# A change to a kernel

A Trainium2 kernel in raw Bass. Each change is traced through the code before it is run; then its result is given, and at the end why.

## The inputs

From the reference program:

~~~python
D_MODEL = 1024
BATCH = 1
SEQ = 1024
DEPTH = 1
CONV_WIDTH = D_MODEL // 2
RWKV_WIDTH = D_MODEL - CONV_WIDTH
RWKV_HEAD = 64
RWKV_HEADS = RWKV_WIDTH // RWKV_HEAD
CONV_K = 31
DECAY_LORA = 64
A_LORA = 64
GATE_LORA = 160
D_FF = 2816
FFN_CONV_K = 3
N_RWKV_IN = 3 * RWKV_WIDTH + DECAY_LORA + A_LORA + GATE_LORA
N_IN = 2 * CONV_WIDTH + N_RWKV_IN
RWKV_SPLITS = (RWKV_WIDTH, 2 * RWKV_WIDTH, 3 * RWKV_WIDTH,
               3 * RWKV_WIDTH + DECAY_LORA, 3 * RWKV_WIDTH + DECAY_LORA + A_LORA)
RMS_EPS = 1e-6
LN_EPS = 1e-5
LNX_EPS = 64e-5
DEPTH_2 = 2
HEAD_DIM = 64
ATTN_WIDTH = D_MODEL
N_Q_HEADS = ATTN_WIDTH // HEAD_DIM
N_KV_HEADS = N_Q_HEADS // 4
Q_PER_KV = N_Q_HEADS // N_KV_HEADS
KV_WIDTH = N_KV_HEADS * HEAD_DIM
WINDOW = 128
ATTN_BLOCK = 128
D_INNER = D_MODEL
SSM_HEAD_DIM = 64
N_SSM_HEADS = D_INNER // SSM_HEAD_DIM
N_SSM_GROUPS = 2
SSM_HEADS_PER_GROUP = N_SSM_HEADS // N_SSM_GROUPS
D_STATE = 128
CONV_WIDTH_2 = 4
CHUNK = 128
RMS_EPS_2 = 1e-5
def setup_inputs(seed=0):
    out = dict(first_inputs(seed))
    for name, value in second_inputs(seed + 1).items():
        if name != "x":
            out[name + "_2"] = value
    return out
def setup_inputs(seed=0):
    import zlib
    import numpy as np
    out = dict(_drawn_inputs(seed))
    spreads = {}
    factors = {'mix_post_g': 3.131,
     'conv_dw_b': 6.601,
     'conv_ln_g': 3.947,
     'conv_ln_b': 8.0,
     'w2': 4.409,
     'k_k': 4.347,
     'k_a': 3.777,
     'lnx_g': 5.781,
     'lnx_b': 8.0,
     'ffn_pre_g': 2.762,
     'ffn_post_g': 3.897,
     'ffn_dw_b': 6.919,
     'conv_b_2': 5.768,
     'd_skip_2': 2.752,
     'ssm_norm_w_2': 8.0,
     'sinks_2': 5.386}
    for name, (base, spread) in spreads.items():
        noise = np.random.default_rng([zlib.crc32(name.encode()), seed]).standard_normal(out[name].shape)
        drawn = base * np.exp(spread * noise) if base else spread * noise
        out[name] = __import__('jax').numpy.asarray(drawn.astype(out[name].dtype))
    for name, factor in factors.items():
        out[name] = (out[name] * factor).astype(out[name].dtype)
    return out
~~~

## The kernel

This version passes the check below. Parts that the changes do not touch are left out, as marked.

~~~python
from collections import namedtuple
from contextlib import ExitStack
import numpy as np
import concourse.bass as bass
from concourse import mybir
F32 = mybir.dt.float32
F32R = mybir.dt.float32r
ACT = mybir.ActivationFunctionType
ALU = mybir.AluOpType
AX = mybir.AxisListType.X
P = 128
T = 1024
# ... lines 13 to 16 left out
CW = 512
CT = CW // P
CONV_K = 31
CPAD = CONV_K - 1
HD = 64
RH = CW // HD
LORA = 64
GLORA = 160
CH = 64
BLK = 16
D_FF = 2816
FT = D_FF // P
# ... lines 29 to 34 left out
SH = DI // HD
# ... lines 36 to 47 left out
COLS = {}
# ... lines 49 to 69 left out
    parts = {
        "ident": i == j, "ones": i >= 0 * j, "headsel": (j % 32) == 2 * (j // 32) + i // HD,
        "headpick": np.concatenate([(i % 32) == 2 * q + j // HD for q in range(4)], axis=1),
        "incl_up": r <= n, "diag_up": block & (r < n), "incl_up_2": r <= n, "strict_up": r < n,
        "diag_low": block & (r > n), "off_low": ~block & (r > n), "ident_heads": r == n,
        "chunk_row": np.broadcast_to(np.arange(T) % CH != 0, (P, T)), "tri": i <= j,
# ... lines 76 to 83 left out
def flat(ap):
    return ap.rearrange("p a b -> p (a b)")
# ... lines 86 to 90 left out
    return ctx.enter_context(m.nc.sbuf_tensor(f"{name}_sb{m.tensors}", shape, F32, side="right"))
# ... lines 92 to 97 left out
        self.used = []
# ... lines 99 to 101 left out
    m.PS = m.ctx.enter_context(nc.psum_tensor("PS", [P, 8, 512], F32))
# ... lines 103 to 109 left out
    m.col = lambda name, k=0, n=1: m.cols[:, COLS[name][0] + k:COLS[name][0] + k + n]
    m.const = lambda name: m.consts[:, CONSTS[name][0]:CONSTS[name][0] + CONSTS[name][1]]
# ... lines 112 to 114 left out
        self.eng, self.sem, self.n = eng, sem, 0
# ... lines 116 to 126 left out
    m.used = []
# ... lines 128 to 131 left out
        self.m, self.s, self.sub, self.slots, self.bank, self.row = m, s, sub, slots, bank, row
        self.k_in = [s.k_in0, s.k_in1, s.k_in2, s.k_in3, s.k_in4, s.k_in5, s.k_in6, s.k_in7]
    def load(self, sp, k):
        at = 3 * D * self.sub
# ... lines 136 to 156 left out
        both = m.small[:, 32:32 + 2 * KT]
        turned = m.PS[:, self.bank, :].rearrange("p (c g a) -> p g c a", c=4, g=4)[:, :, :, 0]
# ... lines 159 to 166 left out
def bank2(m, b, rows=P):
# ... lines 168 to 276 left out
def half_product(m, pe, WH, WL, HH, HL, bank, half, ready=None):
# ... lines 278 to 284 left out
def in_projection(m, MIX, RKQ, V, LO, WA, G2, HH, HL, h):
    nc, t, PS = m.nc, m.t, m.PS
    with ExitStack() as ctx:
# ... lines 288 to 300 left out
        N = len(jobs)
        column = {"u": 0, "gate": CW, "rkv": 2 * CW, "lora": 5 * CW}
        width = lambda job: GLORA - P if job == ("lora", 2) else P
        rows = width
# ... lines 305 to 307 left out
        pair = lambda n: n % 4
# ... lines 309 to 381 left out
        def _(dve):
# ... lines 383 to 388 left out
            def tap():
# ... lines 390 to 392 left out
                if k == 0:
                    ins = v.tensor_scalar(out, u, w, m.col("conv_b", q), ALU.mult, ALU.add)
                else:
                    ins = v.scalar_tensor_tensor(out=out, in0=u, scalar=w, in1=out, op0=ALU.mult, op1=ALU.add)
# ... lines 397 to 420 left out
def mixing_operands(m, MIX, RKQ, LO, WA, GM, G2, A, CS, PC, bonus, LB):
    nc, t, PS = m.nc, m.t, m.PS
    QW = 2 * P
    SLOTS = 3
    with ExitStack() as ctx:
# ... lines 426 to 443 left out
        both = m.small[:, 32:32 + 2 * KT]
        rows = lambda g: slice(32 * g, 32 * g + 32)
        part = lambda g: slice(QW * g, QW * (g + 1))
        pair = lambda n: PS[:, 2 * n:2 * n + 2, :].rearrange("p a b -> p (a b)")
# ... lines 448 to 472 left out
        def _(pe):
            def quarters(bank, left, src, first, last_one):
# ... lines 475 to 486 left out
            def ada(j):
# ... lines 488 to 490 left out
                k, bank = j % KT, 5 if j < KT else 1
# ... lines 492 to 504 left out
            def key_sum(q):
                pe.wait_ge(s.sq, q + 1)
                quarters(4, m.const("headsel")[:, 32 * q:32 * q + 32], SQ[:, q % 2], q == 0, q == CT - 1).then_inc(s.ss, 1)
# ... lines 508 to 511 left out
            def rk_sum(q):
                pe.wait_ge(s.rk, q + 1)
                quarters(4, rk_sel[:, q], RKP, q == 0, q == CT - 1).then_inc(s.rks, 1)
            def ln_sum(q):
                pe.wait_ge(s.lnq, q + 1)
                quarters(0, m.const("ones")[:, 0:32], SQ[:, 0], q == 0, q == CT - 1).then_inc(s.lnss, 1)
# ... lines 518 to 579 left out
        def _(act):
            def square(q):
                if q >= 2:
                    act.wait_ge(s.ss, q - 1)
                nc.scalar.activation(SQ[:, q % 2], K(q), ACT.Square, scale=m.col("k_k", q)).then_inc(s.sq, 1)
            def decay_and_rate(q):
                act.wait_ge(s.z, q + 1)
                nc.scalar.activation(CS[:, q], pair(0), ACT.Sigmoid, bias=m.col("w0", q)).then_inc(s.sig, 1)
                nc.scalar.activation(A[:, q], pair(1), ACT.Sigmoid, bias=m.col("a0", q)).then_inc(s.sig, 1)
# ... lines 589 to 624 left out
            nc.scalar.copy(AROW, PS[:, 5, :]).then_inc(s.acopy, 1)
# ... lines 626 to 629 left out
            nc.scalar.copy(as_wide(LB[:]), wide(1)).then_inc(s.lnc, 1)
            act.wait_ge(s.gb, 1)
            nc.scalar.copy(GM[0], flat(PS[:, 0:2, :]))
            nc.scalar.copy(GM[1], flat(PS[:, 2:4, :])).then_inc(s.gates, 1)
            act.wait_ge(s.rks, CT)
            nc.scalar.copy(BO[:], PS[:, 4, 0:QW]).then_inc(s.rkc, 1)
        @block.vector
        def _(dve):
            v = nc.vector
            def first(q):
                dve.wait_ge(s.sq, q + 1)
                dve.wait_ge(s.sig, 2 * q + 2)
                if q >= 2:
                    dve.wait_ge(s.kmod, q - 1)
                v.tensor_scalar(EX[:, q % 2, 0], A[:, q], m.col("k_a", q), om[:, q:q + 1], ALU.mult, ALU.add
                                ).then_inc(s.ka, 1)
                v.tensor_tensor_scan(CS[:, q], m.const("chunk_row"), CS[:, q], 0.0, ALU.mult, ALU.add).then_inc(s.scan, 1)
                dve.wait_ge(s.ka, q + 1)
                v.tensor_tensor(K(q), K(q), EX[:, q % 2, 0], ALU.mult).then_inc(s.kmod, 1)
            def second(q):
                ex1, ex2 = EX[:, q % 2, 0], EX[:, q % 2, 1]
                by_chunk = lambda ap: ap.rearrange("p (c n) -> p c n", n=CH)
                dve.wait_ge(s.knb, 2 * q + 2)
                v.tensor_tensor(Q(q), Q(q), pair(3), ALU.mult).then_inc(s.kkn, 1)
# ... lines 654 to 670 left out
                v.tensor_tensor(A[:, q], A[:, q], ex1, ALU.mult).then_inc(s.ex_done, 1)
            v.memset(eps, LN_EPS).then_inc(s.eps, 1)
            for q in range(CT):
                v.tensor_scalar(Q(q), K(q), m.col("k_k", q), None, ALU.mult).then_inc(s.kq, 1)
            v.tensor_scalar(om[:], m.col("k_a", 0, CT), -1.0, 1.0, ALU.mult, ALU.add).then_inc(s.sel, 1)
            v.tensor_tensor(rk_sel[:], m.const("headsel").rearrange("p (q c) -> p q c", c=32),
                            m.col("r_k", 0, CT).unsqueeze(2).to_broadcast([P, CT, 32]), ALU.mult).then_inc(s.sel, 1)
# ... lines 678 to 694 left out
            turned = PS[:, 5, :].rearrange("p (c g a) -> p g c a", c=4, g=4)[:, :, :, 0]
# ... lines 696 to 701 left out
            v.scalar_tensor_tensor(out=m.mod_scale[:, 1], in0=both[:, KT:2 * KT], scalar=1.0,
                                   in1=m.col("pre_g", KT, KT), op0=ALU.add, op1=ALU.mult)
# ... lines 704 to 710 left out
            v.tensor_copy(bonus[:].rearrange("p (g a h) -> p g a h", g=4, a=2),
                          PS[:, 0:4, 0:64].rearrange("p g (a h) -> p g a h", a=2)[:, :, :, 0:RH]).then_inc(s.bonus, 1)
def rwkv_recurrence(m, RKQ, V, A, PC, LO, G2, bonus, MIX, LB):
    nc, t, PS = m.nc, m.t, m.PS
    with ExitStack() as ctx:
        tok = m.HT[:, 4:8].rearrange("p (g a) (b c) -> p g (a b) c", g=2, b=2)
        BR = alloc(m, ctx, "b_products", [P, 2, RH, 2, CH])
        GR = alloc(m, ctx, "k_products", [P, 2, RH, 2, CH])
        N2 = alloc(m, ctx, "n_parts", [P, 2, 2 * RH * CH])
        P2 = alloc(m, ctx, "power2", [P, 2, 2 * RH * CH])
        P4 = alloc(m, ctx, "power4", [P, 2, 2 * RH * CH])
        IB = alloc(m, ctx, "block_inverse", [P, 2, RH, CH])
        MT = alloc(m, ctx, "transition", [P, 2, 2, CT, HD])
        S = alloc(m, ctx, "state", [P, 3, CT, HD])
        st = alloc(m, ctx, "stats", [P, 2, 4, RH])
        square_of = lambda ap: ap.rearrange("p g (a h c) -> p g a h c", a=2, h=RH)
        wide_of = lambda ap: ap.rearrange("p g (h c) -> p g h c", h=RH)
        ND, NE = (square_of(N2[:])[:, :, i] for i in range(2))
# ... lines 729 to 734 stand in the diff
        block = ctx.enter_context(nc.Block())
        state = lambda k, c: S[:, (2 * k + c) % 3]
        unit_cols = lambda k: slice(k * P, (k + 1) * P)
        Yk = lambda k: RKQ[:, CT:2 * CT, unit_cols(k)]
        Y2k = lambda k: RKQ[:, 0:CT, unit_cols(k)]
# ... lines 740 to 776 stand in the diff
                emptied[key] = (eng, count[eng])
            if name != "Y":
# ... lines 779 to 788 stand in the diff
        every = [(f, par, 4 * par + f, 2 * f + par) for f in range(CT) for par in range(2)]
# ... lines 790 to 795 stand in the diff
            sp.dma_start(LNX[:, 1], t.lnx_b.to_broadcast([P, CW])).then_inc(s.rows_in, 16)
        @block.tensor
        def _(pe):
            pe.wait_ge(s.init, 1)
            def by_chunk(bank, left, right, width=CH, start=True, stop=True, check=False):
                for f, par, i, h in every:
                    for c in range(2):
                        b, at = (bank, i * CH) if width == CH else (bank + par, f * width)
# ... lines 804 to 816 stand in the diff
                if name in ("TRa", "TRb"):
                    if name == "TRa" and k >= 2:
                        pe.wait_ge(s.bonus, k - 1)
                    for i in range(2):
                        for f in range(CT):
# ... lines 822 to 842 stand in the diff
                elif name == "SQ1b":
                    last = by_chunk(b0, ND[:, g], BR[:, g, :, 1])
# ... lines 845 to 886 stand in the diff
                elif name == "H2":
                    empty(pe, (k, g, "H1"))
                    empty(pe, (k, g, "F2"))
# ... lines 890 to 904 stand in the diff
                    for f, par, i, h in every:
# ... lines 906 to 923 stand in the diff
                        empty(pe, (k, g, "S0"))
                    else:
                        pe.wait_ge(s.pe, filled[k, g, "SA"])
# ... lines 927 to 937 stand in the diff
                        for c in range(2):
                            last = pe.matmul(PS[half(c), b0, hcol(2 * f + 1 - c)], RKQ[feat(1 - c), f, chunk(c)],
                                             state(k, c)[feat(1 - c), f], start=False, stop=True,
                                             skip_group_check=True)
                elif name == "GT":
                    pe.matmul(PS[:, b0, :], LO[:, 1, cols], G2[:, 0], start=True, stop=False)
                    last = pe.matmul(PS[:, b0, :], LO[0:GLORA - P, 2, cols], G2[0:GLORA - P, 1], start=False, stop=True)
                elif name == "YT":
                    pe.wait_ge(s.y_ready, k + 1)
                    for f in range(CT):
                        last = pe.transpose(PS[:, b0, f * P:(f + 1) * P], Yk(k)[:, f], m.const("ident"))
                last.then_inc(s.pe, 1)
        @block.scalar
        def _(act):
            def square(k):
                empty(act, (k, k % 2, "Y"))
                nc.scalar.activation(Y2k(k), Yk(k), ACT.Square).then_inc(s.squared, 1)
            def root(k):
                act.wait_ge(s.varied, k + 1)
                nc.scalar.activation(st[:, k % 2, 1], st[:, k % 2, 1], ACT.Sqrt, scale=1.0 / HD, bias=m.small[:, 0:1]
                                     ).then_inc(s.rooted, 1)
            both = lambda b0: PS[:, b0:b0 + 2, :].rearrange("p a c -> p (a c)")
            def turned(key, b0):
# ... lines 961 to 985 stand in the diff
                    ins = nc.scalar.copy(flat(ZZ[:, g]), both(b0))
# ... lines 987 to 996 stand in the diff
                if name == "SQ2b" and k >= 2:
                    root(k - 2)
                if name == "Z" and k == TT - 1:
                    square(TT - 2)
                if name == "H2" and k == TT - 1:
# ... lines 1002 to 1009 stand in the diff
                y, rows = Yk(k), lambda i: LNX[:, i].rearrange("p (q c) -> p q c", q=CT)
                pool.wait_ge(s.normed, k + 1)
                nc.gpsimd.tensor_tensor(y, y, rows(0), ALU.mult).then_inc(s.gained, 1)
                pool.wait_ge(s.gained, 3 * k + 1)
                nc.gpsimd.tensor_tensor(y, y, rows(1), ALU.add).then_inc(s.gained, 1)
                pool.wait_ge(s.gained, 3 * k + 2)
                pool.wait_ge(s.bonus, k + 1)
                nc.gpsimd.tensor_tensor(y, y, VBk(k), ALU.add).then_inc(s.gained, 1)
            pool.wait_ge(s.rows_in, 32)
            ident = m.const("ident_heads").unsqueeze(1).to_broadcast([P, RH, CH])
            for k in range(TT):
                g = k % 2
                empty(pool, (k, g, "PB"))
                nc.gpsimd.tensor_tensor(IB[:, g], BR[:, g, :, 1], ident, ALU.add).then_inc(s.ib, 1)
                empty(pool, (k, g, "TRa"))
                nc.gpsimd.tensor_tensor(
                    VBk(k).rearrange("p f (a c) -> p f a c", a=2),
                    tok[:, g, 0].rearrange("p (f a c) -> p f a c", f=CT, a=2),
                    bonus[:, k * RH:(k + 1) * RH].rearrange("p (f a) -> p f a", a=2).unsqueeze(3).to_broadcast(
# ... lines 1029 to 1036 left out
        def _(dve):
# ... lines 1038 to 1044 left out
            wide = lambda ap: ap.unsqueeze(3).to_broadcast([P, CT, 2, HD])
            def mask(name, n=1):
                at = CONSTS[name][0]
                return m.consts[:, at:at + n * CH].unsqueeze(1).to_broadcast([P, RH, n * CH])
            def y_variance(k):
                dve.wait_ge(s.squared, k + 1)
                v.tensor_reduce(stat(k, 1), heads(Y2k(k)), AX, ALU.add).then_inc(s.varied, 1)
            def y_normed(k):
                dve.wait_ge(s.rooted, k + 1)
                do(v.reciprocal(st[:, k % 2, 2], st[:, k % 2, 1]))
                v.tensor_tensor(heads(Yk(k)), heads(Yk(k)), wide(stat(k, 2)), ALU.mult).then_inc(s.normed, 1)
            def y_gated(k):
                dve.wait_ge(s.gained, 3 * k + 3)
                empty(dve, (k, k % 2, "GT"))
# ... lines 1059 to 1073 stand in the diff
                                          ALU.mult)
                elif name == "N":
# ... lines 1076 to 1094 stand in the diff
                elif name in ("S0", "S1"):
                    c = int(name[1])
                    ins = v.tensor_tensor(state(k, c + 1), B[:, 0:CT * HD].rearrange("p (f i) -> p f i", f=CT),
                                          PC[:, :, 2 * k + c].unsqueeze(2).to_broadcast([P, CT, HD]), ALU.mult)
                elif name == "Y":
                    do(v.tensor_reduce(stat(k, 0), of_bank(B), AX, ALU.add))
                    do(v.tensor_scalar(st[:, g, 0], st[:, g, 0], 1.0 / HD, None, ALU.mult))
                    ins = v.tensor_tensor(heads(Yk(k)), of_bank(B), wide(stat(k, 0)), ALU.subtract)
                ins.then_inc(s.dve, 1)
# ... lines 1104 to 1107 left out
            for part in (y_variance, y_normed, y_gated):
                part(TT - 1)
def out_projection(m, tiles, w, GM, X, dst):
    nc, t, PS = m.nc, m.t, m.PS
    with ExitStack() as ctx:
# ... lines 1113 to 1138 left out
        def _(pe):
# ... lines 1140 to 1145 left out
            for q in range(KT):
# ... lines 1147 to 1153 left out
                if q < KT - 1:
                    last.then_inc(s.used, 1)
            pe.wait_ge(s.prod, G)
            pe.sem_inc(s.used, 1)
# ... lines 1158 to 1166 left out
        def _(act):
            def part(n):
                g, q = n // KT, n % KT
                if g:
                    act.wait_ge(s.used, q + 1)
                if q >= CT and not g:
                    i = q - CT
                    nc.scalar.activation(tiles[q], tiles[q], ACT.Silu, scale=m.col("conv_ln_g", i),
                                         bias=m.col("conv_ln_b", i)).then_inc(s.gate, 1)
                    act.wait_ge(s.gate, i + 1)
                nc.scalar.copy(TH[:, q], tiles[q][:, g * NH:(g + 1) * NH]).then_inc(s.high, 1)
            for q in range(KT):
                act.wait_ge(raw_in[q % 2], 16 * (q // 2 + 1))
                nc.scalar.copy(WH[:, q], RAW[:, q % 2]).then_inc(s.whigh, 1)
# ... lines 1181 to 1192 left out
        def _(dve):
            v = nc.vector
            def rest(n):
                g, q = n // KT, n % KT
                if g:
                    dve.wait_ge(s.used, q + 1)
# ... lines 1199 to 1216 left out
def up_projection(m, MID, HH, HL, h):
    nc, t, PS = m.nc, m.t, m.PS
    with ExitStack() as ctx:
# ... lines 1220 to 1222 left out
        Z = alloc(m, ctx, "z", [P, 2, T])
# ... lines 1224 to 1226 left out
        col = lambda name, at: m.cols[:, bass.ds(at + COLS[name][0], 1)]
# ... lines 1228 to 1268 left out
        def _(act):
            h.scalar(act)
            with act.Fori(0, FT // 2) as i:
                for j in range(2):
# ... lines 1273 to 1280 left out
                    nc.scalar.activation(Z[:, 0], Z[:, 0], ACT.Silu).then_inc(s.silu, 1)
        @block.vector
        def _(dve):
# ... lines 1284 to 1287 left out
            with dve.Fori(0, FT // 2) as i:
                for j in range(2):
                    for c in range(2):
                        n = 2 * j + c
                        dve.wait_ge(s.tap2, i * 4 + n + 1)
                        for tap in (1, 2):
                            z = Z[:, c, tap:T]
                            ins = v.scalar_tensor_tensor(out=z, in0=bank2(m, n)[:, 0:T - tap],
                                                         scalar=col("ffn_w", i * 6 + (j + c * FT) * 3 + 2 - tap),
                                                         in1=z, op0=ALU.mult, op1=ALU.add)
                            if tap == 1:
                                ins.then_inc(s.chain, 1)
                                dve.wait_ge(s.chain, i * 4 + n + 1)
                        ins.then_inc(s.ps_free, 1)
                    dve.wait_ge(s.silu, i * 2 + j + 1)
                    dve.wait_ge(s.ps_free, i * 4 + 2 * j + 2 + 4)
                    v.tensor_tensor(MID[:, bass.ds(i * 2 + j, 1), :].rearrange("p a b -> p (a b)"), Z[:, 0],
                                    Z[:, 1], ALU.mult).then_inc(s.mid, 1)
def down_projection(m, MID, GM, src, dst, ahead):
    nc, t, PS = m.nc, m.t, m.PS
    SLOTS, LAST = 5, 4
    with ExitStack() as ctx:
# ... lines 1310 to 1322 left out
        steps = [(half, q) for half in range(2) for q in range(FT)]
# ... lines 1324 to 1339 left out
        def _(pool):
            for i in range(len(steps)):
                pool.wait_ge(raw_in[i % 2], 16 * (i // 2 + 1))
                if i >= SLOTS:
                    pool.wait_ge(s.used, i - SLOTS + 1)
# ... lines 1345 to 1465 left out
class StepSizes:
# ... lines 1467 to 1469 left out
        self.rows = alloc(m, ctx, "dt_rows", [P, 2, SH])
# ... lines 1471 to 1499 left out
    def vector(self, dve):
# ... lines 1501 to 1503 left out
        by_head = lambda ap: ap.rearrange("p (c h) -> p c h", h=SH)
        every = lambda row: row.unsqueeze(1).to_broadcast([P, TT, SH])
# ... lines 1506 to 1531 left out
def projections_and_attention(m, layer, w, sinks, HH, HL, x, step, attn_d, xbc_d, gate_d, primed):
    nc, t, PS = m.nc, m.t, m.PS
    G4 = 4
    with ExitStack() as ctx:
# ... lines 1536 to 1555 left out
        N = len(units)
        lo = lambda nb: P if nb == 0 else 0
        first = [("k", 0), ("k", 1), ("v", 0), ("v", 1), ("dt", 0), ("q", 0), ("q", 1), ("za", 0), ("za", 1)]
# ... lines 1559 to 1570 left out
        before = {job: sum(o[0] in ("xbc", "zs") for o in staged[:j] if slot[o] == slot[job])
# ... lines 1572 to 1579 left out
        pair = lambda n: 2 + n % 2
# ... lines 1581 to 1601 left out
        def _(pe):
            def half_tile(n, half):
# ... lines 1604 to 1607 left out
                bank = 2 * pair(n) + half
# ... lines 1609 to 1617 left out
            def scores(u):
                g, nb = units[u]
# ... lines 1620 to 1875 left out
def state_space_and_mix(m, layer, d_skip, xbc_d, gate_d, rows_d, attn_d, y_d, src, w, ln_g, ln_b, dst, ahead,
                        DT, A, NA, EI, DE, CD):
    nc, t, PS, X = m.nc, m.t, m.PS, m.HT
    GW = DI // SG
    SLOTS, WS = 3, 9
    UNITS, FREE = 4 * TT, 2 * TT + 2
    with ExitStack() as ctx:
# ... lines 1883 to 1885 left out
        YT = alloc(m, ctx, "y_turned", [P, 2, KT, P])
# ... lines 1887 to 1889 left out
        YS = alloc(m, ctx, "y_and_state", [P, 4, DI])
# ... lines 1891 to 1901 left out
        Y, S = YS[:, 0:2], YS[:, 2:4]
# ... lines 1903 to 1915 left out
        by_head = lambda ap: ap.rearrange("p (h c) -> p h c", h=SH)
# ... lines 1917 to 1919 left out
        bank = lambda u: 5 + 2 * (u % 2) if u < FREE else (u - FREE) % 4
        RESIDUAL = [0, 1, 4, TT]
        before = lambda u: u - 1 if u < FREE else u - 3
# ... lines 1923 to 1933 left out
        chunk = lambda ap: ap.rearrange("k p t -> p k t")
        part = lambda h: slice(h % 2 * HD, (h % 2 + 1) * HD)
        turned = lambda h: PS[part(h), 2 + h // 8, h % 8 // 2 * P:(h % 8 // 2 + 1) * P]
# ... lines 1937 to 2183 left out
            def first(i):
                act.wait_ge(first_in[i // 4], 16)
                nc.scalar.copy(WH[:, i], raw[:, i]).then_inc(s.whigh, 1)
# ... lines 2187 to 2286 left out
            def first(i):
                dve.wait_ge(s.whigh, i + 1)
                v.tensor_tensor(WL[:, i], raw[:, i], WH[:, i], ALU.subtract).then_inc(s.wfirst, 1)
# ... lines 2290 to 2420 left out
def first_block(m, gate, x_mid, dst, ahead):
    nc, t = m.nc, m.t
    with ExitStack() as whole:
        GM = [gate, on_the_right(m, whole, "gate", [P, D])[:]]
        with ExitStack() as mixing:
            MIX = alloc(m, mixing, "mix", [P, CT, T])
            V = alloc(m, mixing, "values", [P, CT, T])
            with ExitStack() as operands:
# ... lines 2429 to 2432 left out
                with ExitStack() as parts:
                    HH = alloc(m, parts, "h_high", [P, KT, T], F32R)
                    with ExitStack() as early:
                        ADA = alloc(m, early, "ada_rows", [P, KT, T])
# ... lines 2437 to 2458 left out
def second_layer(m, i, src, dst, primed, after):
# ... lines 2460 to 2464 left out
    rows_d = m.nc.dram_tensor(f"running_sums_{i}", (TT * SH, P), F32, kind="Internal").ap()
# ... lines 2466 to 2496 left out
    parts = {
        "c": column(a["c"][0]), "ada_b": _np.concatenate([column(ada[i]) for i in (0, 1, 3, 4)], axis=1),
        "pre_g": _np.concatenate([column(a["mix_pre_g"][0]), column(a["ffn_pre_g"][0])], axis=1),
        "mu": column(mu), "conv_b": column(a["conv_dw_b"][0]), "conv_ln_g": column(a["conv_ln_g"][0]),
        "conv_ln_b": column(a["conv_ln_b"][0]), "w0": column(a["w0"][0]), "a0": column(a["a0"][0]),
        "k_k": column(a["k_k"][0]), "k_a": column(a["k_a"][0]), "r_k": column(a["r_k"][0].reshape(-1)),
# ... lines 2503 to 2537 left out
~~~

## The check

Each version is built for the chip and then run in the instruction-level simulator with its race detector on. The run must end, and the outputs must be finite and agree with the reference within bounds. A version can fail by a data race, a semaphore race, a deadlock, NaN or inf, wrong values, a read of memory that it has not written, or a refusal by the build. The simulator fills memory that was never written with NaN and refuses most reads of bytes that still belong to an earlier tile. The race detector takes semaphore waits and drains, with what follows from them, as order. Queue order serves between TensorE's matmuls and transposes, except in the row-tile case below; on another engine it does not order a compute instruction's write after an earlier compute instruction's read, whatever the distance. It also counts as data races, when nothing orders them, two engines on one PSUM bank and 32-partition quadrant, reads included; two matmuls from different row tiles of one tiling mode into one bank and quadrant; and two Pool instructions in which different Q7 cores both read or both write the same 16 partitions, the cores being counted from each operand's start partition. A wait on an engine's compute instruction covers its earlier compute instructions. Most reads of SBUF or PSUM bytes last written under another tensor's name are refused, padding included.

## Change 1, to the kernel above

~~~diff
--- before.py
+++ after.py
@@ -729,6 +729,7 @@
         ZZ, WU, XR = wide_of(N2[:]), wide_of(P2[:]), wide_of(P4[:])
         PW2, PW4 = square_of(P2[:]), square_of(P4[:])
         P8, FQ = PW2[:, :, 0], PW2[:, :, 1]
+        PI = MT[:].rearrange("p g a f c -> p g (a f) c")
         FT_, FF = GR[:, :, :, 1], BR[:, :, :, 1]
         LNX = LO[:, 0].rearrange("p (a c) -> p a c", a=2)
         s = phase(m, "rows_in pe act dve bonus ib normed gained eps chain init squared varied rooted y_ready")
@@ -740,37 +741,41 @@
         GTk = lambda k: RKQ[:, 2 * CT:3 * CT, unit_cols(k)]
         VBk = lambda k: A[:, 0:CT, unit_cols(k)]
         MIX_Y = V
-        steps = [("PB", 2, "dve", 1.2), ("N", 2, "dve", 0.6), ("TRa", 2, "act", 1.8), ("SQ1a", 1, "dve", 1.0),
-                 ("SQ1b", 1, "act", 1.0), ("TRb", 2, "act", 1.8), ("AP1", 1, "dve", 1.0), ("SQ2a", 1, "dve", 1.0),
-                 ("SQ2b", 1, "act", 1.0), ("PG", 2, "dve", 1.2), ("AP2", 1, "dve", 1.0), ("SQ3", 1, "act", 1.0),
-                 ("GV", 1, "act", 1.0), ("AP3", 1, "dve", 1.0), ("FR", 1, "act", 1.0),
-                 ("FF", 1, "dve", 1.0), ("Z", 2, "act", 1.2), ("F2", 1, "dve", 1.0), ("H1", 0, "dve", 1.2),
-                 ("H2", 0, "act", 1.2), ("MT", 2, "dve", 1.0), ("ZT", 2, "dve", 1.0), ("YT", 1, "act", 0.9),
-                 ("SA", 3, None, 3.0), ("S0", 0, "dve", 1.0), ("GT", 1, "act", 2.2), ("S1", 0, "dve", 1.0), ("YX", 0, None, 0.6),
+        steps = [("PB", 2, "dve", 1.1), ("N", 2, "dve", 0.6), ("TRa", 2, "act", 1.8), ("SQ1a", 1, "dve", 1.0),
+                 ("SQ1b", 1, "act", 1.0), ("TRb", 2, "act", 1.8), ("AP1", 4, "dve", 0.55), ("SQ2a", 4, "dve", 0.55),
+                 ("SQ2b", 4, "act", 0.55), ("PG", 2, "dve", 1.0), ("AP2", 4, "dve", 0.55), ("SQ3", 4, "act", 0.55),
+                 ("GV", 4, "act", 0.55), ("AP3", 1, "dve", 1.0), ("FR", 4, "act", 0.55),
+                 ("FF", 4, "dve", 0.55), ("Z", 2, "act", 1.0), ("F2", 1, "dve", 1.0), ("H1", 0, "dve", 1.7),
+                 ("H2", 0, "act", 1.7), ("MT", 2, "dve", 0.6), ("ZT", 2, "dve", 0.6), ("YT", 1, "act", 0.9),
+                 ("SA", 3, None, 3.0), ("S0", 0, "dve", 0.6), ("GT", 1, "act", 2.2), ("S1", 0, "dve", 0.9), ("YX", 0, None, 0.4),
                  ("Y", 0, "dve", 0.0)]
         whole = sum(cost for *_, cost in steps)
+        parts_of = lambda *banks: tuple((b, h) for b in banks for h in range(2))
+        pairs = {2: (parts_of(0, 1), parts_of(2, 3)), 1: tuple(parts_of(b) for b in range(4)),
+                 4: (parts_of(0, 1), parts_of(2, 3))}
         plan = []
         for k in range(TT + 2):
-            at, g, used = k * whole / 2, k % 2, {b: -1 for b in range(4)}
-            banks_of = {}
+            at, g, used = k * whole / 2, k % 2, {part: -1 for part in parts_of(*range(4))}
+            parts = {}
             for i, (name, n, eng, cost) in enumerate(steps):
-                if n == 2:
-                    own = min(((0, 1), (2, 3)), key=lambda pair: max(used[b] for b in pair))
-                elif n == 1:
-                    own = (3,) if name == "GT" else (min((b for b in range(4) if name != "F2" or b not in banks_of["Z"]),
-                                                         key=lambda b: used[b]),)
+                if name == "GT":
+                    own = parts_of(3)
+                elif n in pairs:
+                    own = min((o for o in pairs[n] if name != "F2" or not set(o) & set(parts["Z"])),
+                              key=lambda o: max(used[part] for part in o))
                 else:
-                    own = {"SA": (0, 1, 2), "S0": (0,), "S1": (1,), "YX": (2,), "Y": (2,)}.get(name) or banks_of["Z"]
-                for b in own:
-                    used[b] = i
-                banks_of[name] = own
+                    own = {"SA": parts_of(0, 1, 2), "S0": parts_of(0), "S1": parts_of(1), "YX": parts_of(2),
+                           "Y": parts_of(2)}.get(name) or parts["Z"]
+                for part in own:
+                    used[part] = i
+                parts[name] = own
                 who = k - 2 if name == "YT" else k
                 if 0 <= who < TT and (k < TT or name == "YT"):
-                    plan.append((at, (who, g, name, eng, tuple(4 * g + b for b in own))))
+                    plan.append((at, (who, g, name, eng, tuple((4 * g + b, h) for b, h in own))))
                 at += cost
         plan = [step for _, step in sorted(plan, key=lambda step: round(step[0], 3))]
         count, filled, emptied, before, last_in, done = {"act": 0, "dve": 0}, {}, {}, {}, {}, 0
-        for k, g, name, eng, banks in plan:
+        for k, g, name, eng, own in plan:
             key = (k, g, name)
             if eng is not None:
                 count[eng] += 1
@@ -779,10 +784,10 @@
                 done += 1
             filled[key] = done if name != "Y" else filled[k, g, "YX"]
             joins = name in ("H1", "H2", "S0", "S1", "YX", "Y")
-            before[key] = [] if joins else sorted({last_in[b] for b in banks if b in last_in})
+            before[key] = [] if joins else sorted({last_in[part] for part in own if part in last_in})
             if eng is not None:
-                for b in banks:
-                    last_in[b] = key
+                for part in own:
+                    last_in[part] = key
         def empty(eng, key):
             who, n = emptied[key]
             eng.wait_ge(s.act if who == "act" else s.dve, n)
@@ -790,6 +795,11 @@
         half = lambda c: slice(c * CH, (c + 1) * CH)
         feat = lambda par: slice(par * HD, (par + 1) * HD)
         hcol = lambda h: slice(h * HD, (h + 1) * HD)
+        quarters = [(f, par, c) for f in range(CT) for par in range(2) for c in range(2)]
+        plain = lambda f, par, c: (half(c), CT * par + f)
+        first = lambda f, par, c: (half(c ^ par), CT * par + f)
+        home = lambda f, par, c: (half(c), CT * (c ^ par) + f)
+        away = lambda f, par, c: (half(c ^ par), CT * c + f)
         @block.sync
         def _(sp):
             sp.dma_start(LNX[:, 0], t.lnx_g.to_broadcast([P, CW])).then_inc(s.rows_in, 16)
@@ -804,13 +814,20 @@
                         last = pe.matmul(PS[half(c), b, at:at + width], left[half(c), i], right[half(c), i],
                                          start=start and (width == CH or f == 0), stop=stop, skip_group_check=check)
                 return last
-            for k, g, name, eng, banks in plan:
+            def by_quarter(bank, col, left, left_at, right, right_at, out_at, width=CH, stop=True, check=False):
+                for f, par, c in quarters:
+                    (rows, i), (_, j), (out, n) = left_at(f, par, c), right_at(f, par, c), out_at(f, par, c)
+                    at = col + n % CT * width
+                    last = pe.matmul(PS[out, bank + n // CT, at:at + width], left[rows, i], right[rows, j],
+                                     start=width == CH or f == 0, stop=stop, skip_group_check=check)
+                return last
+            for k, g, name, eng, own in plan:
                 key = (k, g, name)
                 if name == "Y":
                     continue
                 for other in before[key]:
                     empty(pe, other)
-                b0 = banks[0]
+                b0, col = own[0][0], own[0][1] * CT * CH
                 cols = unit_cols(k)
                 chunk = lambda c: slice(k * P + c * CH, k * P + (c + 1) * CH)
                 v, nb, kn, q = (tok[:, g, i] for i in range(4))
@@ -822,21 +839,26 @@
                             src = ((V[:, f], A[:, f]) if name == "TRa" else
                                    (RKQ[:, CT + f], RKQ[:, 2 * CT + f]))[i]
                             last = pe.transpose(PS[:, b0 + i, f * P:(f + 1) * P], src[:, cols], m.const("ident"))
-                elif name in ("PB", "PG"):
-                    for f in range(CT):
-                        for par in range(2):
-                            for c in range(2):
-                                left = A[feat(par), f, chunk(c)] if name == "PB" else RKQ[feat(par), CT + f, chunk(c)]
-                                last = pe.matmul(
-                                    PS[half(c), b0 + par, f * P:(f + 1) * P].rearrange("p (a n) -> p a n", a=2), left,
-                                    RKQ[feat(par), f:f + 2 * CT + 1:2 * CT, chunk(c)], start=True, stop=True)
+                elif name == "PB":
+                    for f, par, c in quarters:
+                        left, right = A[feat(par), f, chunk(c)], RKQ[feat(par), f:f + 2 * CT + 1:2 * CT, chunk(c)]
+                        if par == 0:
+                            pe.matmul(PS[half(c), b0, f * P:(f + 1) * P].rearrange("p (a n) -> p a n", a=2), left, right,
+                                      start=True, stop=True)
+                        else:
+                            pe.matmul(PS[half(c), b0 + 1, f * P:f * P + CH], left, right[:, 0], start=True, stop=True)
+                            last = pe.matmul(PS[half(1 - c), b0 + 1, f * P + CH:(f + 1) * P], left, right[:, 1],
+                                             start=True, stop=True)
+                elif name == "PG":
+                    for f, par, c in quarters:
+                        last = pe.matmul(PS[half(c), b0 + par, f * P:(f + 1) * P].rearrange("p (a n) -> p a n", a=2),
+                                         RKQ[feat(par), CT + f, chunk(c)],
+                                         RKQ[feat(par), f:f + 2 * CT + 1:2 * CT, chunk(c)], start=True, stop=True)
                 elif name == "N":
-                    for f in range(CT):
-                        for par in range(2):
-                            for c in range(2):
-                                last = pe.matmul(PS[half(c), b0 + par, f * CH:(f + 1) * CH],
-                                                 RKQ[feat(par), 2 * CT + f, chunk(c)], A[feat(par), f, chunk(c)],
-                                                 start=True, stop=True)
+                    for f, par, c in quarters:
+                        rows, _ = first(f, par, c)
+                        last = pe.matmul(PS[rows, b0 + par, f * CH:(f + 1) * CH], RKQ[feat(par), 2 * CT + f, chunk(c)],
+                                         A[feat(par), f, chunk(c)], start=True, stop=True)
                 elif name == "SQ1a":
                     empty(pe, (k, g, "N"))
                     last = by_chunk(b0, BR[:, g, :, 1], ND[:, g])
@@ -845,42 +867,43 @@
                 elif name == "AP1":
                     empty(pe, (k, g, "SQ1a"))
                     pe.wait_ge(s.ib, k + 1)
-                    last = by_chunk(b0, PW2[:, g, 0], IB[:, g])
+                    last = by_quarter(b0, col, PI[:, g], first, IB[:, g], first, home)
                 elif name == "SQ2a":
                     empty(pe, (k, g, "SQ1b"))
-                    last = by_chunk(b0, PW2[:, g, 1], PW2[:, g, 0])
+                    last = by_quarter(b0, col, PW2[:, g, 1], first, PW2[:, g, 0], first, home)
                 elif name == "SQ2b":
-                    last = by_chunk(b0, PW2[:, g, 0], PW2[:, g, 1])
+                    last = by_quarter(b0, col, PW2[:, g, 0], first, PW2[:, g, 1], first, home)
                 elif name == "GV":
                     empty(pe, (k, g, "PG"))
                     empty(pe, (k, g, "TRa"))
-                    for f, par, i, h in every:
-                        for c in range(2):
-                            last = pe.matmul(PS[half(c), b0, i * CH:(i + 1) * CH], GR[half(c), g, i, 1],
-                                             v[half(c), hcol(h)], start=True, stop=True)
+                    for f, par, c in quarters:
+                        (rows, i), (out, n) = plain(f, par, c), away(f, par, c)
+                        at = col + n % CT * CH
+                        last = pe.matmul(PS[out, b0 + n // CT, at:at + CH], GR[rows, g, i, 1], v[rows, hcol(2 * f + par)],
+                                         start=True, stop=True)
                 elif name == "AP2":
                     empty(pe, (k, g, "SQ2a"))
                     empty(pe, (k, g, "AP1"))
-                    last = by_chunk(b0, PW4[:, g, 0], IB[:, g])
+                    last = by_quarter(b0, col, PI[:, g], home, IB[:, g], home, away)
                 elif name == "SQ3":
                     empty(pe, (k, g, "SQ2b"))
-                    last = by_chunk(b0, PW4[:, g, 1], PW4[:, g, 0])
+                    last = by_quarter(b0, col, PW4[:, g, 1], home, PW4[:, g, 0], home, away)
                 elif name == "AP3":
                     empty(pe, (k, g, "SQ3"))
                     empty(pe, (k, g, "AP2"))
                     last = by_chunk(b0, P8[:, g], IB[:, g])
                 elif name == "FR":
                     empty(pe, (k, g, "AP3"))
-                    last = by_chunk(b0, NE[:, g], IB[:, g])
+                    last = by_quarter(b0, col, NE[:, g], first, IB[:, g], away, home)
                 elif name == "FF":
-                    last = by_chunk(b0, IB[:, g], NE[:, g])
+                    last = by_quarter(b0, col, IB[:, g], away, NE[:, g], first, home)
                 elif name == "F2":
                     empty(pe, (k, g, "FR"))
                     empty(pe, (k, g, "FF"))
                     last = by_chunk(b0, FF[:, g], FT_[:, g])
                 elif name == "Z":
                     empty(pe, (k, g, "GV"))
-                    last = by_chunk(b0, IB[:, g], XR[:, g], P, True, False, True)
+                    last = by_quarter(b0, 0, IB[:, g], away, XR[:, g], away, home, P, False, True)
                 elif name == "H1":
                     empty(pe, (k, g, "Z"))
                     last = by_chunk(b0, FT_[:, g], ZZ[:, g], P, False, False, True)
@@ -890,15 +913,15 @@
                     last = by_chunk(b0, FQ[:, g], ZZ[:, g], P, False, True, True)
                 elif name == "MT":
                     empty(pe, (k, g, "H2"))
-                    for f, par, i, h in every:
-                        for c in range(2):
-                            last = pe.matmul(PS[feat(par), b0 + c, f * HD:(f + 1) * HD], WU[half(c), g, i, 0:HD],
-                                             nb[half(c), hcol(h)], start=True, stop=True)
+                    for f, par, c in quarters:
+                        rows, i = home(f, par, c)
+                        last = pe.matmul(PS[feat(par), b0 + c, f * HD:(f + 1) * HD], WU[rows, g, i, 0:HD],
+                                         nb[rows, hcol(2 * f + par)], start=True, stop=True)
                 elif name == "ZT":
-                    for f, par, i, h in every:
-                        for c in range(2):
-                            last = pe.matmul(PS[feat(par), b0 + c, f * CH:(f + 1) * CH], WU[half(c), g, i, 0:HD],
-                                             BR[half(c), g, i, 0], start=True, stop=True)
+                    for f, par, c in quarters:
+                        (rows, i), (_, j) = home(f, par, c), plain(f, par, c)
+                        last = pe.matmul(PS[feat(par), b0 + c, f * CH:(f + 1) * CH], WU[rows, g, i, 0:HD],
+                                         BR[rows, g, j, 0], start=True, stop=True)
                 elif name == "SA":
                     empty(pe, (k, g, "MT"))
                     empty(pe, (k, g, "ZT"))
@@ -906,18 +929,18 @@
                         for c in range(2):
                             pe.matmul(PS[feat(par), b0 + c, f * HD:(f + 1) * HD], kn[half(c), hcol(h)],
                                       v[half(c), hcol(h)], start=f == 0, stop=False, skip_group_check=True)
-                    for f, par, i, h in every:
-                        for c in range(2):
-                            pe.matmul(PS[feat(par), b0 + c, f * HD:(f + 1) * HD], nb[half(c), hcol(h)],
-                                      WU[half(c), g, i, HD:P], start=False, stop=False, skip_group_check=True)
+                    for f, par, c in quarters:
+                        rows, i = home(f, par, c)
+                        pe.matmul(PS[feat(par), b0 + c, f * HD:(f + 1) * HD], nb[rows, hcol(2 * f + par)],
+                                  WU[rows, g, i, HD:P], start=False, stop=False, skip_group_check=True)
                     for f, par, i, h in every:
                         for c in range(2):
                             pe.matmul(PS[half(c), b0 + 2, hcol(h)], GR[half(c), g, i, 0], v[half(c), hcol(h)],
                                       start=h == 0, stop=False, skip_group_check=True)
-                    for f, par, i, h in every:
-                        for c in range(2):
-                            last = pe.matmul(PS[half(c), b0 + 2, hcol(h)], BR[half(c), g, i, 0], WU[half(c), g, i, HD:P],
-                                             start=False, stop=False, skip_group_check=True)
+                    for f, par, c in quarters:
+                        (rows, i), (_, j) = home(f, par, c), plain(f, par, c)
+                        last = pe.matmul(PS[rows, b0 + 2, hcol(2 * f + par)], BR[rows, g, j, 0], WU[rows, g, i, HD:P],
+                                         start=False, stop=False, skip_group_check=True)
                 elif name in ("S0", "S1"):
                     c = int(name[1])
                     if c:
@@ -927,11 +950,11 @@
                         if k:
                             empty(pe, (k - 1, 1 - g, "S1"))
                     for f, par, i, h in every:
-                        pe.matmul(PS[feat(par), b0, f * HD:(f + 1) * HD], MT[feat(par), g, c, f], state(k, c)[feat(par), f],
-                                  start=False, stop=True, skip_group_check=True)
-                    for f in range(CT):
-                        last = pe.matmul(PS[half(c), 4 * g + 2, hcol(2 * f + c)], RKQ[feat(c), f, chunk(c)],
-                                         state(k, c)[feat(c), f], start=False, stop=True, skip_group_check=True)
+                        last = pe.matmul(PS[feat(par), b0, f * HD:(f + 1) * HD], MT[feat(par), g, c, f], state(k, c)[feat(par), f],
+                                         start=False, stop=True, skip_group_check=True)
+                    for f, d in [(f, d) for f in range(CT) for d in range(2)] if c else []:
+                        last = pe.matmul(PS[half(d), 4 * g + 2, hcol(2 * f + d)], RKQ[feat(d), f, chunk(d)],
+                                         state(k, d)[feat(d), f], start=False, stop=True, skip_group_check=True)
                 elif name == "YX":
                     pe.wait_ge(s.pe, filled[k, g, "S1"])
                     for f in range(CT):
@@ -961,25 +984,28 @@
                 act.wait_ge(s.pe, filled[key])
                 nc.scalar.copy(MIX_Y[:, :, unit_cols(key[0])], PS[:, b0, :].rearrange("p (q c) -> p q c", q=CT)
                                ).then_inc(s.act, 1)
-            for k, g, name, eng, banks in plan[:-2]:
+            for k, g, name, eng, own in plan[:-2]:
                 if eng != "act":
                     continue
-                key, b0 = (k, g, name), banks[0]
+                key, b0, col = (k, g, name), own[0][0], own[0][1] * CT * CH
                 if name == "YT":
                     turned(key, b0)
                     continue
                 act.wait_ge(s.pe, filled[key])
                 B = PS[:, b0, :]
+                two = PS[:, b0:b0 + 2, col:col + CT * CH] if b0 % 2 == 0 else None
+                of_slots = lambda ap: ap.rearrange("p (a f) c -> p a (f c)", a=2)
                 if name == "TRa":
                     ins = nc.scalar.copy(flat(tok[:, g, 0:2]), both(b0))
                 elif name == "TRb":
                     ins = nc.scalar.copy(flat(tok[:, g, 2:4]), both(b0))
                 elif name == "GV":
                     act.wait_ge(s.act, emptied[(k, g, "TRb")][1])
-                    for par in range(2):
-                        nc.scalar.copy(XR[:, g, 4 * par:4 * par + 4, 0:HD], tok[:, g, 3].rearrange(
+                    for par, c in [(par, c) for par in range(2) for c in range(2)]:
+                        nc.scalar.copy(XR[half(c ^ par), g, CT * c:CT * (c + 1), 0:HD], tok[half(c), g, 3].rearrange(
                             "p (f a c) -> p a f c", f=CT, a=2)[:, par])
-                    ins = nc.scalar.copy(XR[:, g, :, HD:P], B.rearrange("p (h c) -> p h c", h=RH))
+                    ins = nc.scalar.copy(XR[:, g, :, HD:P].rearrange("p (a f) c -> p a f c", a=2),
+                                         two.rearrange("p a (f c) -> p a f c", f=CT))
                 elif name == "GT":
                     ins = nc.scalar.copy(GTk(k), B.rearrange("p (q c) -> p q c", q=CT))
                 elif name == "Z":
@@ -987,10 +1013,11 @@
                 elif name == "H2":
                     ins = nc.scalar.copy(flat(WU[:, g]), both(b0))
                 elif name == "FR":
-                    ins = nc.scalar.copy(FT_[:, g], B.rearrange("p (h c) -> p h c", h=RH))
+                    ins = nc.scalar.copy(FT_[:, g].rearrange("p (a f) c -> p a f c", a=2),
+                                         two.rearrange("p a (f c) -> p a f c", f=CT))
                 else:
                     out = {"SQ1b": PW2[:, g, 1], "SQ2b": PW4[:, g, 1], "SQ3": P8[:, g]}[name]
-                    ins = nc.scalar.copy(flat(out), B)
+                    ins = nc.scalar.copy(flat(out), B) if name == "SQ1b" else nc.scalar.copy(of_slots(out), two)
                 ins.then_inc(s.act, 1)
                 if name == "TRb" and k >= 2:
                     square(k - 2)
@@ -1002,8 +1029,8 @@
                     root(TT - 2)
             square(TT - 1)
             root(TT - 1)
-            for k, g, name, eng, banks in plan[-2:]:
-                turned((k, g, name), banks[0])
+            for k, g, name, eng, own in plan[-2:]:
+                turned((k, g, name), own[0][0])
         @block.gpsimd
         def _(pool):
             def gain(k):
@@ -1059,15 +1086,19 @@
                 v.tensor_tensor(Yk(k), Yk(k), GTk(k), ALU.mult).then_inc(s.y_ready, 1)
             after = {"AP1": y_variance, "AP2": y_normed, "F2": y_gated}
             late = {"H1": y_variance, "MT": y_normed, "S1": y_gated}
-            for k, g, name, eng, banks in plan:
+            ident_rows = m.const("ident_heads").unsqueeze(1).to_broadcast([P, RH, HD])
+            ident_of = m.const("ident_heads").unsqueeze(1).unsqueeze(1).to_broadcast([P, 2, CT, HD])
+            slots = lambda ap: ap.rearrange("p (a f) c -> p a f c", a=2)
+            for k, g, name, eng, own in plan:
                 if eng != "dve":
                     continue
-                key, b0 = (k, g, name), banks[0]
+                key, b0, col = (k, g, name), own[0][0], own[0][1] * CT * CH
                 dve.wait_ge(s.pe, filled[key])
                 B = PS[:, b0, :]
-                both = flat(PS[:, b0:b0 + len(banks), :])
+                both = flat(PS[:, b0:b0 + 2, :]) if len(own) == 4 else None
                 by_head = lambda ap: ap.rearrange("p (h c) -> p h c", h=RH)
-                two = PS[:, b0:b0 + len(banks), 0:CT * CH].rearrange("p a (f c) -> p a f c", f=CT)
+                two = (PS[:, b0:b0 + 2, col:col + CT * CH].rearrange("p a (f c) -> p a f c", f=CT)
+                       if b0 % 2 == 0 else None)
                 if name in ("PB", "PG"):
                     out, names = (BR, "incl_up") if name == "PB" else (GR, "incl_up_2")
                     ins = v.tensor_tensor(out[:, g].rearrange("p h a c -> p h (a c)"), by_head(both), mask(names, 2),
@@ -1076,19 +1107,24 @@
                     quads = lambda ap: ap.rearrange("p (a f) c -> p a f c", a=2)
                     v.tensor_tensor(quads(ND[:, g]), two, quads(mask("diag_low")), ALU.mult)
                     ins = v.tensor_tensor(quads(NE[:, g]), two, quads(mask("off_low")), ALU.mult)
-                elif name in ("SQ1a", "SQ2a"):
-                    ins = v.tensor_copy(flat((PW2 if name == "SQ1a" else PW4)[:, g, 0]), B)
-                elif name in ("AP1", "AP2", "AP3"):
+                elif name == "SQ1a":
+                    v.tensor_copy(flat(PW2[:, g, 0]), B)
+                    ins = v.tensor_tensor(PI[:, g], by_head(B), ident_rows, ALU.add)
+                elif name == "SQ2a":
+                    v.tensor_copy(slots(PW4[:, g, 0]), two)
+                    ins = v.tensor_tensor(slots(PI[:, g]), two, ident_of, ALU.add)
+                elif name in ("AP1", "AP2"):
+                    ins = v.tensor_copy(slots(IB[:, g]), two)
+                elif name == "AP3":
                     ins = v.tensor_tensor(flat(IB[:, g]), flat(IB[:, g]), B, ALU.add)
                 elif name == "FF":
-                    ins = v.tensor_copy(FF[:, g], by_head(B))
+                    ins = v.tensor_copy(slots(FF[:, g]), two)
                 elif name == "F2":
                     ins = v.tensor_copy(flat(FQ[:, g]), B)
                 elif name == "H1":
                     ins = v.tensor_copy(flat(ZZ[:, g]), both)
                 elif name == "MT":
-                    ident = m.const("ident_heads").unsqueeze(1).unsqueeze(1).to_broadcast([P, 2, CT, HD])
-                    ins = v.tensor_tensor(MT[:, g], two, ident, ALU.add)
+                    ins = v.tensor_tensor(MT[:, g], two, ident_of, ALU.add)
                 elif name == "ZT":
                     r = RKQ[:, 0:CT, unit_cols(k)].rearrange("p f (a c) -> p a f c", a=2)
                     ins = v.tensor_tensor(r, two, r, ALU.add)
~~~

### Trace

1. Diff in order.
 - `PI` is a view of `MT`.
 - The steps table has new costs and kind 4. Ownership moves from banks to (bank, half) parts; `last_in` is keyed by part, and `before` looks it up for the step's own parts.
 - Four layouts and `quarters` are added.
 - `by_quarter` is added, with `col` as a column offset.
 - PB and N write new positions in PS.
 - AP1, SQ2a, SQ2b, AP2, SQ3, GV, FR, FF and Z use the new layouts; MT, ZT and SA read WU in `home`.
 - The S0 output products move into S1.
 - ACT: GV copies cross partitions, and FR, SQ2b and SQ3 read two half banks.
 - DVE: SQ1a and SQ2a also write PI. AP1 and AP2 copy instead of adding.

2. Do half-bank owners share a bank between engines? `pairs[4]` is `(parts_of(0, 1), parts_of(2, 3))`, and `parts_of(0, 1)` lists both halves of both banks. Kind 4 therefore owns two whole banks, `own[0][1]` is 0, and `col` is 0. It uses columns 0:256 of b0 and b0+1. No second step holds the other half, so a consumer cannot meet a matmul there. `b0 % 2 == 0` holds for kind 4, so `two` is not None where used. `len(own) == 4` holds for PB, PG and H1, the users of `both`.

3. Plan order. The costs sum to 28.3, so a unit starts every 14.15.
 - Local starts: AP1 7.3, SQ2a 7.85, AP2 9.95, Z 13.7, F2 14.7, MT 19.1, SA 21.2, S0 24.2, S1 27.0, YX 27.9, Y 28.3.
 - Unit 0's Y ties with unit 2's PB at 28.3. After rounding, the stable sort keeps unit 0 first because it was appended first.
 - Last unit: ACT runs `square(TT - 2)` after Z at local 13.7, while Y of TT-2 sits at 14.15. YX (13.75) and Y need only PE and DVE work, and nothing between them waits for ACT. No cycle appears.
 - y_variance after AP1(k), root after SQ2b(k) and y_normed after AP2(k) keep their order.

4. Is PI, living in MT, overwritten while read? SQ1a of unit 2 writes PI[:, 0] at 28.3+3.5=31.8. S1 of unit 0 reads MT at 27.0. DVE waits for `filled` of SQ1a, and matmuls complete in program order (the Trainium skill, TensorE page), so the read has ended. SQ2a rewrites PI after AP1 read it, and its `s.pe` wait covers AP1. AP2 does `empty(pe, (k, g, "SQ2a"))` before reading. MT overwrites PI at 19.1, behind `s.pe`, past AP2. The middle pair k=3, 5 uses g=1 with the same spacing. Closed.

5. Layouts. `first` is rows c^par, slot 4par+f; `home` is rows c, slot 4(c^par)+f; `away` is rows c^par, slot 4c+f. Each maps the 16 quarters one to one onto 8 slots × 2 halves.
 - PB, par=1: `right[:, 1]` lands in half(1-c), slot 4+f, which is `first`; `right[:, 0]` stays plain. N writes `first`. SQ1a and SQ1b are slot by slot, hence `first`.
 - AP1, SQ2a and SQ2b take first·first to home. AP2 and SQ3 take home·home to away. AP3 is position by position in away.
 - FR reads NE first (rows c^par) and IB away (rows c^par), and writes home. FF is the mirror. F2 stays home.
 - Z is away·away to home, and H1 and H2 add slot by slot in home.
 - MT, ZT and SA read WU rows c with nb and BR rows c. Contraction rows match everywhere.
 The printed masks `r <= n` and `r == n` are position masks; the left-out lines defining `r` and `block` are taken as the same for both halves, since the old layout applied them to both chunks.

6. Do two row tiles write one bank and quadrant?
 - AP1: rows c^par, bank c^par. AP2: rows c, bank c. FR and Z: rows c^par, bank c^par. GV: rows c, away bank c. MT and ZT: rows c, bank c. N, PB and PG: rows par, bank par. In these steps each bank has one row tile.
 - Z puts row tile 0 into bank b0 on half(1) (c=1, par=1); H1 puts row tile 1 there. `empty(pe, (k, g, "Z"))` precedes H1, and the ACT copy it waits on itself waited for Z's `s.pe`. Ordered.
 - SA against S0: S0 keeps `pe.wait_ge(s.pe, filled[k, g, "SA"])`.
 - Bank 4g+2: SA writes rows c to half c, S1 writes feat(d) to half(d), the same tile. YX crosses tiles but waits for `filled[k, g, "S1"]`.

7. Accumulation bits for Z, `start=... f == 0`. At f=0 the four quarters hit (half0, bank0), (half1, bank1), (half0, bank1), (half1, bank0), each once. Later f find the bits clear on their columns and overwrite. The Trainium skill's PSUM page gives clearing per bank × written quadrants, so no start wipes the other half. H1 and H2 then add. Stop and check arrive as `False, True`, as intended.

8. Moved output products. In S1 the loop over d reads state(k, 0) and state(k, 1); S1 waits for `empty` of S0, which covers state(k, 1). State(k, 0) sits in slot 2k%3, next written by S0 of k+1 as slot (2k+3)%3, at 38.35 against YX 27.9. DVE there waits for PE past YX. `last` in S0 is now assigned in the MT loop, so its increment is on a real matmul.

9. Changed inputs for waits.
 - AP2 no longer reads PW4, but SQ3 reads PW4[0] from DVE's SQ2a; AP2's `empty` of SQ2a comes earlier on PE, and SQ3 waits for SQ2b. Covered.
 - SQ2a reads PW2[0]; AP1 has waited for SQ1a. SQ1a has two DVE writes, the increment is on the second, and a wait covers the earlier one.
 - IB: AP1 waits for `s.ib`, and the DVE copy waits for AP1. AP3 adds in place after `s.pe`.
 - XR shares P4 with PW4; ACT waits for GV's PE count, past SQ3.

10. GV's copies: XR[half(c ^ par), g, 4c:4c+4, 0:HD] takes tok[half(c), g, 3], head column par. Both have 64 partitions starting at 0 or 64, shape [64, 4, 64]. The four copies fill all eight slots in `away`. ACT has waited for TRb. The PSUM part is [P, 2, 4, 64] on both sides. No unwritten byte remains.

11. Operand shapes: PI[:, g] is [P, 8, 64] like `by_head(B)`; `slots(...)` is [P, 2, 4, 64] like `two`; `of_slots(P8[:, g])` is [P, 2, 256] like ACT's `two`. All engines named may access PSUM. No allocation is added.

12. Arithmetic: (I + X) applied to IB equals the old IB + X applied to IB, since left operand positions are unchanged. Only fp32 rounding differs.

13. No fault remains. The riskiest new access is DVE writing PI over MT, closed by the `filled` wait for SQ1a after S1 of k-2. The next is H1 after Z across row tiles, closed by `empty(pe, (k, g, "Z"))`. The forecast is a pass.

Verdict before the run: it passes the check (chance of passing: 87 in 100).

### Result

The version passed the check.

## Why change 1 passed

A near version failed with a data race:

~~~text
PsumBankConflict: PSUM bank conflict (core 0): DVE READ(PS) and the earlier PE WRITE(PS) both use PSUM bank 2, partitions 0-31, and nothing orders them: the earlier instruction is PE instruction #1505 and engine DVE is only synchronized with PE instructions through #1492.
Prior Instruction I-2715 :  PE Matmult out=[dt.float32@PS_set+1472:[[4096, 64], [1, 64]]] in=[dt.float32@power2_sb37_set+192:[[2048, 64], [1, 64]], dt.float32@power2_sb37_set+704:[[2048, 64], [1, 64]]] start_tensor_calc=True stop_tensor_calc=True tile_size=(64, 64) tile_position=(0, 0) 
[cut]
~~~

From that version to this one:

~~~diff
--- before.py
+++ after.py
@@ -753,5 +753,5 @@
         parts_of = lambda *banks: tuple((b, h) for b in banks for h in range(2))
         pairs = {2: (parts_of(0, 1), parts_of(2, 3)), 1: tuple(parts_of(b) for b in range(4)),
-                 4: tuple(((b, h), (b + 1, h)) for b in (0, 2) for h in range(2))}
+                 4: (parts_of(0, 1), parts_of(2, 3))}
         plan = []
         for k in range(TT + 2):
~~~

The risk was a PSUM bank shared by two steps, one still being written by PE while DVE or ACT reads the other. The plan tracks ownership by part: `before[key]` looks up `last_in[part]` only for the step's own parts. The near version gave kind 4 `((b, h), (b + 1, h))`, so two steps could hold different halves of the same two banks with no wait between them.

Its message shows this. The PE write starts at 1472 = 2·512 + 448, which is bank 2, column 256 + 3·64, inside half 1. Its inputs start at 192 and 704 of `power2`, which are slot 3 of the two `PW2` squares at g = 0. Only SQ2a and SQ2b multiply the two `PW2` squares. By the near plan AP1 takes half 0 of banks 2 and 3, SQ2a takes half 1 of them, and SQ2b goes to banks 0 and 1, so the writer is SQ2a. The DVE read is not named, but #1505 is the thirteenth of SQ2a's 16 matmuls (f = 3, par = 0, c = 0), so #1492 is AP1's last, and the read is AP1's evacuation. DVE was synchronized only through PE #1492, and the write is #1505.

Here `4: (parts_of(0, 1), parts_of(2, 3))` makes each kind-4 step own both halves of both banks. Any later step on them that is not in `joins` must run `empty(pe, other)` on the last occupant first. The columns `by_quarter` writes and `two` reads are then alone in their banks.

The deciding rule is bank × 32-partition quadrant, whatever the columns. It comes from the check's text, the message and the skill's PSUM page, which also reports the collision on trn2.

The trace in hindsight. Step 2 decided it: it read `parts_of(0, 1)` as both halves of both banks, so no second step holds the other half. The near run confirms that this ownership was the weak point. Recounted and right: the cost sum 28.3, the starts in step 3, the four quarters of step 7, the state slots of step 8.

Step 12 is false in "left operand positions are unchanged": AP1's left operand moves from `by_chunk`'s plain positions to `first`, and AP2's to `home`. The products still match because both operands move together.

Step 5 rested on the left-out definitions of `r` and `block`, and step 3's "No cycle appears" on the left-out lines that use `late`. The pass settles both for the simulator; a chip was not run.

To carry over. When a change packs PSUM steps into part-banks and tracks waits per part, check that no two steps can hold different columns of one bank and quadrant with one being written while another engine reads.
